# Final RMS norm: mean and epsilon folded into the column-sum matmul, with the last accumulations and transposes reordered

A Trainium2 kernel in Tile, reviewed for correctness before it was run.

## The reference

~~~python
import math
import jax, jax.numpy as jnp
from jax import lax
import numpy as np
D_MODEL = 1024
BATCH = 1
SEQ = 512
DEPTH = 1
DEC_BATCH = 8
DEC_SEQ = 4
PAST_LEN = 4096
PAGE_SIZE = 128
D_RNN = D_MODEL
N_LRU_BLOCKS = 8
LRU_BLOCK = D_RNN // N_LRU_BLOCKS
CONV_LRU = 4
LRU_C = 8.0
N_HEADS = 8
N_KV = 2
HEAD_DIM = D_MODEL // N_HEADS
WINDOW = 128
N_BUCKETS = 32
MAX_EXACT = N_BUCKETS // 2
MAX_DISTANCE = 128
D_FF = 4 * D_MODEL
CONV_FF = 3
EPS = 1e-6
Q_COLS = N_HEADS * HEAD_DIM
KV_COLS = N_KV * HEAD_DIM
IN_COLS = D_RNN + Q_COLS + 2 * KV_COLS + 2 * D_MODEL
kernel_name = "hawk_swa_sink_convffn_step"
def _rmsnorm(x, g):
    x32 = x.astype(jnp.float32)
    y = x32 * lax.rsqrt(jnp.mean(x32 * x32, axis=-1, keepdims=True) + EPS) * g.astype(jnp.float32)
    return y.astype(x.dtype)
def _causal_dwconv(x, prev, w, b):
    width = w.shape[0]
    xx = jnp.concatenate([prev.astype(x.dtype), x], axis=1)
    y = lax.conv_general_dilated(xx, w[:, None, :].astype(x.dtype), window_strides=(1,), padding='VALID',
                                 dimension_numbers=('NWC', 'WIO', 'NWC'), feature_group_count=x.shape[-1])
    return y + b.astype(x.dtype), xx[:, -(width - 1):]
def _rg_lru(x, h0, wr, br, wi, bi, lam, pos0):
    B, T, _ = x.shape
    x32 = x.astype(jnp.float32)
    xb = x32.reshape(B, T, N_LRU_BLOCKS, LRU_BLOCK)
    r = jax.nn.sigmoid(jnp.einsum('btnc,ncd->btnd', xb, wr.astype(jnp.float32)).reshape(B, T, D_RNN) + br.astype(jnp.float32))
    i = jax.nn.sigmoid(jnp.einsum('btnc,ncd->btnd', xb, wi.astype(jnp.float32)).reshape(B, T, D_RNN) + bi.astype(jnp.float32))
    log_a = -LRU_C * r * jax.nn.softplus(-lam.astype(jnp.float32))
    a = jnp.exp(log_a)
    mult = jnp.sqrt(jnp.maximum(-jnp.expm1(2.0 * log_a), 0.0))
    pos = pos0 + jnp.arange(T)
    mult = jnp.where((pos == 0)[None, :, None], 1.0, mult)
    bterm = mult * (i * x32)
    bterm = jnp.concatenate([bterm[:, :1] + a[:, :1] * h0.astype(jnp.float32)[:, None], bterm[:, 1:]], axis=1)
    def combine(left, right):
        a1, b1 = left
        a2, b2 = right
        return a1 * a2, a2 * b1 + b2
    _, h = lax.associative_scan(combine, (a, bterm), axis=1)
    return h.astype(x.dtype), h[:, -1]
def _t5_bucket(d):
    n = jnp.maximum(d, 0)
    nf = jnp.maximum(n, 1).astype(jnp.float32)
    large = MAX_EXACT + (jnp.log(nf / MAX_EXACT) / math.log(MAX_DISTANCE / MAX_EXACT)
                         * (N_BUCKETS - MAX_EXACT)).astype(jnp.int32)
    large = jnp.minimum(large, N_BUCKETS - 1)
    return jnp.where(n < MAX_EXACT, n, large)
def _band_attention(qb, kb, vb, d, valid, sink, rel_bias):
    B, N, Tq, H, HD = qb.shape
    Tk = kb.shape[2]
    G = H // N_KV
    qg = qb.reshape(B, N, Tq, N_KV, G, HD)
    s = jnp.einsum('bnqkgd,bnskd->bnkgqs', qg, kb).astype(jnp.float32) * (HD ** -0.5)
    bias = rel_bias.astype(jnp.float32)[_t5_bucket(d)]
    bias = jnp.transpose(bias, (2, 0, 1)).reshape(N_KV, G, Tq, Tk)
    s = jnp.where(valid[None, :, None, None], s + bias, -jnp.inf)
    sk = sink.astype(jnp.float32).reshape(1, 1, N_KV, G, 1, 1)
    m = jnp.maximum(jnp.max(s, axis=-1, keepdims=True), sk)
    p = jnp.exp(s - m)
    p = p / (jnp.sum(p, axis=-1, keepdims=True) + jnp.exp(sk - m))
    o = jnp.einsum('bnkgqs,bnskd->bnqkgd', p.astype(vb.dtype), vb)
    return o.reshape(B, N * Tq, H * HD)
def _mixer(h, lru_h0, lru_conv_prev, k_cache, v_cache, pos0, w_in, conv_w, conv_b, wr, br, wi, bi, lam,
           w_lru_o, w_attn_o, w_out, sink, rel_bias):
    B, T, _ = h.shape
    proj = h @ w_in
    c0 = D_RNN
    c1 = c0 + Q_COLS
    c2 = c1 + KV_COLS
    c3 = c2 + KV_COLS
    xr, q, k, v, g = jnp.split(proj, [c0, c1, c2, c3], axis=-1)
    g_lru, g_attn = jnp.split(g, 2, axis=-1)
    xc, conv_state = _causal_dwconv(xr, lru_conv_prev, conv_w, conv_b)
    lru_out, h_last = _rg_lru(xc, lru_h0, wr, br, wi, bi, lam, pos0)
    q = q.reshape(B, T, N_HEADS, HEAD_DIM)
    k = k.reshape(B, T, N_KV, HEAD_DIM)
    v = v.reshape(B, T, N_KV, HEAD_DIM)
    if k_cache is None:
        nb = T // WINDOW
        qb = q.reshape(B, nb, WINDOW, N_HEADS, HEAD_DIM)
        def blocks(z):
            zpad = jnp.concatenate([jnp.zeros((B, WINDOW) + z.shape[2:], z.dtype), z], axis=1)
            prev = zpad[:, :T].reshape(B, nb, WINDOW, N_KV, HEAD_DIM)
            cur = z.reshape(B, nb, WINDOW, N_KV, HEAD_DIM)
            return jnp.concatenate([prev, cur], axis=2)
        kb, vb = blocks(k), blocks(v)
        d = (jnp.arange(WINDOW)[:, None] + WINDOW) - jnp.arange(2 * WINDOW)[None, :]
        in_band = (d >= 0) & (d < WINDOW)
        key_exists = (jnp.arange(nb)[:, None, None] > 0) | (jnp.arange(2 * WINDOW)[None, None, :] >= WINDOW)
        valid = in_band[None] & key_exists
        attn = _band_attention(qb, kb, vb, d, valid, sink, rel_bias)
        k_state, v_state = k[:, -WINDOW:], v[:, -WINDOW:]
    else:
        kk = jnp.concatenate([k_cache.astype(k.dtype), k], axis=1)
        vv = jnp.concatenate([v_cache.astype(v.dtype), v], axis=1)
        d = (jnp.arange(T)[:, None] + WINDOW) - jnp.arange(WINDOW + T)[None, :]
        valid = ((d >= 0) & (d < WINDOW))[None]
        attn = _band_attention(q[:, None], kk[:, None], vv[:, None], d, valid, sink, rel_bias)
        k_state, v_state = kk[:, -WINDOW:], vv[:, -WINDOW:]
    merged = jax.nn.sigmoid(g_lru) * (lru_out @ w_lru_o) + jax.nn.sigmoid(g_attn) * (attn @ w_attn_o)
    return merged @ w_out, h_last, conv_state, k_state, v_state
def _conv_ffn(h, prev, w_up, conv_w, conv_b, w_down):
    u = h @ w_up
    u, conv_state = _causal_dwconv(u, prev, conv_w, conv_b)
    val, gate = jnp.split(u, 2, axis=-1)
    return (jax.nn.gelu(gate, approximate=True) * val) @ w_down, conv_state
def _layer(x, lru_h0, lru_conv_prev, k_cache, v_cache, ffn_prev, pos0, l,
           norm_mix_pre, norm_mix_post, norm_ffn_pre, norm_ffn_post, w_in, conv_lru_w, conv_lru_b,
           lru_wr, lru_br, lru_wi, lru_bi, lru_lambda, w_lru_o, w_attn_o, w_out, attn_sink, rel_bias,
           w_up, ffn_conv_w, ffn_conv_b, w_down):
    m, h_last, conv_state, k_state, v_state = _mixer(
        _rmsnorm(x, norm_mix_pre[l]), lru_h0, lru_conv_prev, k_cache, v_cache, pos0,
        w_in[l], conv_lru_w[l], conv_lru_b[l], lru_wr[l], lru_br[l], lru_wi[l], lru_bi[l], lru_lambda[l],
        w_lru_o[l], w_attn_o[l], w_out[l], attn_sink[l], rel_bias)
    x = x + _rmsnorm(m, norm_mix_post[l])
    f, ffn_state = _conv_ffn(_rmsnorm(x, norm_ffn_pre[l]), ffn_prev, w_up[l], ffn_conv_w[l], ffn_conv_b[l], w_down[l])
    x = x + _rmsnorm(f, norm_ffn_post[l])
    return x, h_last, conv_state, k_state, v_state, ffn_state
def setup_inputs(seed: int = 0) -> dict:
    key = jax.random.key(seed)
    ks = jax.random.split(key, 32)
    nrm = lambda k, shape, s: s * jax.random.normal(k, shape, jnp.float32)
    u = jax.random.uniform(ks[20], (DEPTH, D_RNN), jnp.float32, 0.9, 0.999)
    sa = u ** (1.0 / LRU_C)
    return {
        "x_prompt": nrm(ks[0], (BATCH, SEQ, D_MODEL), 1.0),
        "x_sample": nrm(ks[1], (DEC_BATCH, DEC_SEQ, D_MODEL), 1.0),
        "state_lru_h": nrm(ks[2], (DEPTH, DEC_BATCH, D_RNN), 0.5),
        "state_lru_conv": nrm(ks[3], (DEPTH, DEC_BATCH, CONV_LRU - 1, D_RNN), 1.0),
        "cache_win_k": nrm(ks[4], (DEPTH, DEC_BATCH, WINDOW, N_KV, HEAD_DIM), 1.0),
        "cache_win_v": nrm(ks[5], (DEPTH, DEC_BATCH, WINDOW, N_KV, HEAD_DIM), 1.0),
        "state_ffn_conv": nrm(ks[6], (DEPTH, DEC_BATCH, CONV_FF - 1, 2 * D_FF), 1.0),
        "norm_mix_pre": 1.0 + nrm(ks[7], (DEPTH, D_MODEL), 0.05),
        "norm_mix_post": 1.0 + nrm(ks[8], (DEPTH, D_MODEL), 0.05),
        "norm_ffn_pre": 1.0 + nrm(ks[9], (DEPTH, D_MODEL), 0.05),
        "norm_ffn_post": 1.0 + nrm(ks[10], (DEPTH, D_MODEL), 0.05),
        "w_in": nrm(ks[11], (DEPTH, D_MODEL, IN_COLS), D_MODEL ** -0.5),
        "conv_lru_w": nrm(ks[12], (DEPTH, CONV_LRU, D_RNN), CONV_LRU ** -0.5),
        "conv_lru_b": nrm(ks[13], (DEPTH, D_RNN), 0.01),
        "lru_wr": nrm(ks[14], (DEPTH, N_LRU_BLOCKS, LRU_BLOCK, LRU_BLOCK), LRU_BLOCK ** -0.5),
        "lru_br": nrm(ks[15], (DEPTH, D_RNN), 0.1),
        "lru_wi": nrm(ks[16], (DEPTH, N_LRU_BLOCKS, LRU_BLOCK, LRU_BLOCK), LRU_BLOCK ** -0.5),
        "lru_bi": nrm(ks[17], (DEPTH, D_RNN), 0.1),
        "lru_lambda": jnp.log(sa) - jnp.log1p(-sa),
        "w_lru_o": nrm(ks[18], (DEPTH, D_RNN, D_MODEL), D_RNN ** -0.5),
        "w_attn_o": nrm(ks[19], (DEPTH, Q_COLS, D_MODEL), Q_COLS ** -0.5),
        "w_out": nrm(ks[21], (DEPTH, D_MODEL, D_MODEL), D_MODEL ** -0.5),
        "attn_sink": nrm(ks[22], (DEPTH, N_HEADS), 1.0),
        "rel_bias": nrm(ks[23], (N_BUCKETS, N_HEADS), 0.5),
        "w_up": nrm(ks[24], (DEPTH, D_MODEL, 2 * D_FF), D_MODEL ** -0.5),
        "ffn_conv_w": nrm(ks[25], (DEPTH, CONV_FF, 2 * D_FF), CONV_FF ** -0.5),
        "ffn_conv_b": nrm(ks[26], (DEPTH, 2 * D_FF), 0.01),
        "w_down": nrm(ks[27], (DEPTH, D_FF, D_MODEL), D_FF ** -0.5),
    }
def reference(x_prompt, x_sample, state_lru_h, state_lru_conv, cache_win_k, cache_win_v, state_ffn_conv,
              norm_mix_pre, norm_mix_post, norm_ffn_pre, norm_ffn_post, w_in, conv_lru_w, conv_lru_b,
              lru_wr, lru_br, lru_wi, lru_bi, lru_lambda, w_lru_o, w_attn_o, w_out, attn_sink, rel_bias,
              w_up, ffn_conv_w, ffn_conv_b, w_down):
    weights = (norm_mix_pre, norm_mix_post, norm_ffn_pre, norm_ffn_post, w_in, conv_lru_w, conv_lru_b,
               lru_wr, lru_br, lru_wi, lru_bi, lru_lambda, w_lru_o, w_attn_o, w_out, attn_sink, rel_bias,
               w_up, ffn_conv_w, ffn_conv_b, w_down)
    bp = x_prompt.shape[0]
    yp, ys = x_prompt, x_sample
    p_h, p_c, p_k, p_v, p_f = [], [], [], [], []
    s_h, s_c, s_k, s_v, s_f = [], [], [], [], []
    for l in range(DEPTH):
        yp, h1, c1, k1, v1, f1 = _layer(
            yp, jnp.zeros((bp, D_RNN), jnp.float32), jnp.zeros((bp, CONV_LRU - 1, D_RNN), yp.dtype),
            None, None, jnp.zeros((bp, CONV_FF - 1, 2 * D_FF), yp.dtype), 0, l, *weights)
        p_h.append(h1); p_c.append(c1); p_k.append(k1); p_v.append(v1); p_f.append(f1)
        ys, h2, c2, k2, v2, f2 = _layer(
            ys, state_lru_h[l], state_lru_conv[l], cache_win_k[l], cache_win_v[l], state_ffn_conv[l],
            PAST_LEN, l, *weights)
        s_h.append(h2); s_c.append(c2); s_k.append(k2); s_v.append(v2); s_f.append(f2)
    return (yp, ys,
            jnp.stack(p_h), jnp.stack(p_c), jnp.stack(p_k), jnp.stack(p_v), jnp.stack(p_f),
            jnp.stack(s_h), jnp.stack(s_c), jnp.stack(s_k), jnp.stack(s_v), jnp.stack(s_f))
_drawn_inputs = setup_inputs
def setup_inputs(seed=0):
    import zlib
    import numpy as np
    out = dict(_drawn_inputs(seed))
    spreads = {}
    factors = {'ffn_conv_b': 6.958}
    for name, (base, spread) in spreads.items():
        noise = np.random.default_rng([zlib.crc32(name.encode()), seed]).standard_normal(out[name].shape)
        drawn = base * np.exp(spread * noise) if base else spread * noise
        out[name] = __import__('jax').numpy.asarray(drawn.astype(out[name].dtype))
    for name, factor in factors.items():
        out[name] = (out[name] * factor).astype(out[name].dtype)
    return out
~~~

## The kernel before

This version passed the check below.

Parts that the change does not touch are left out, as marked.

~~~python
import math
from contextlib import ExitStack
import numpy as np
import concourse.bass as bass
import concourse.tile as tile
from concourse import mybir
from concourse.masks import make_identity
from concourse._compat import with_exitstack
F32 = mybir.dt.float32
F32R = mybir.dt.float32r
AF = mybir.ActivationFunctionType
ALU = mybir.AluOpType
AX = mybir.AxisListType
P = 128
D = 1024
KD = D // P
SEQ = 512
DB = 8
DT = 4
NS = DB * DT
NT = SEQ + NS
HALF = ((0, 256), (256, NT))
HALF2 = ((0, 272), (272, NT))
HN = 272
BP = SEQ - HN
NH = 8
NKV = 2
HD = 128
WIN = 128
NBK = 32
DFF = 4096
FLAT = SEQ + 7 * DB
FLATU = SEQ + 6 * DB
NEG = -1.0e30
EPS = 1e-6
SCALE = HD ** -0.5
SKEY = 2 * WIN + NKV * NS
S_BUFS = 52
W_BUFS = 12
T_BUFS = 10
RAW_BUFS = 5
SLOT = 568
CH = 4
CHAIN = 10
AHEAD = 4
LOADS = 10
DN_LOADS = 5
APART_S = 30
PLACES = (("a12", "p3", "p1", "a22"), ("a12", "p3", "p1"), ("a12", "p3", "p1"), ("a12",))
E_BUFS = 5
RG_APART = 0
APART = ()
DN_BUFS = 2
SUMS = (4, 3)
NORM_TICKS = (3, 1)
E_AHEAD = {3: 1, 4: 2, 5: 3, 6: 5, 7: 7}
YS = (0.5, 0.5)
HP = 150
NSTART = (1, 0.5)
X1_DVE = (5, 7)
YA = (0.5, 0.5)
YB = (0.5, 0.5)
EARLY = 4
PLAIN = 6
GROUP = (16, 17, 18, 19)
ATTN = (13, 15, 16, 18, 20, 21, 23, 25, 27, 28, 30, 32, 34, 36, 38, 40)
SAMPLE = (38, 42)
GA_TICK = 47
WARM = 6
FILL = 3
KV_TICK = 10
FIRST_LATE = 55
GATES = (55, 57, 59, 61, 73, 74, 75, 76)
EXPS = (64, 64, 65, 66, 79, 79, 80, 81)
SCANS = (67, 68, 69, 71, 82, 83, 84, 85)
GL_TICK = 85
# ... lines 77 to 115 left out
def hawk_step(ctx, tc, I, O):
    nc = tc.nc
    act, dve, pool, pe = nc.scalar, nc.vector, nc.gpsimd, nc.tensor
    keep = ctx.enter_context(tc.tile_pool(name="const", bufs=1))
    sp = ctx.enter_context(tc.tile_pool(name="slots", bufs=S_BUFS))
    wp = ctx.enter_context(tc.tile_pool(name="wsplit", bufs=W_BUFS))
    tp = ctx.enter_context(tc.tile_pool(name="temps", bufs=T_BUFS))
    rp = ctx.enter_context(tc.tile_pool(name="raw", bufs=RAW_BUFS))
    smp = ctx.enter_context(tc.tile_pool(name="small", bufs=4))
    psm = ctx.enter_context(tc.tile_pool(name="psm", bufs=3, space=bass.MemoryType.PSUM))
    psx = ctx.enter_context(tc.tile_pool(name="psx", bufs=5, space=bass.MemoryType.PSUM))
    drp = ctx.enter_context(tc.tile_pool(name="scratch", bufs=1, space=bass.MemoryType.DRAM))
    ctx.enter_context(tc.manual_schedule(engines={pe.engine}))
    mixer = ExitStack()
    cp = mixer.enter_context(tc.tile_pool(name="mixer_const", bufs=1))
    mixer.enter_context(tc.manual_schedule(engines={act.engine, dve.engine, pool.engine}))
    def S(name, dt=F32):
        return sp.tile([P, SLOT], dt, tag="s", name=name)
    def T(name, dt=F32):
        return tp.tile([P, FLAT + 4], dt, tag="t", name=name)
    def RAW(name):
        return rp.tile([P, D], F32, tag="raw", name=name)
    def PM(name):
        return psm.tile([P, 512], F32, tag="mm", name=name)
    def PX(name):
        return psx.tile([P, 512], F32, tag="aux", name=name)
    def SM(name, shape, tag="sm"):
        return smp.tile(shape, F32, tag=tag, name=name)
    def f32(ap):
        return ap.bitcast(F32)
    def mm(out, l, r, start, stop):
        pe.matmul(out, l, r, start=start, stop=stop)
    def sub(out, a, b):
        dve.tensor_tensor(out=out, in0=a, in1=b, op=ALU.subtract)
    def mul(out, a, b):
        dve.tensor_tensor(out=out, in0=a, in1=b, op=ALU.mult)
    def add(out, a, b):
        dve.tensor_tensor(out=out, in0=a, in1=b, op=ALU.add)
    def stt(out, a, s_, b, op0, op1):
        dve.scalar_tensor_tensor(out=out, in0=a, scalar=s_, in1=b, op0=op0, op1=op1)
    side, now, serial, late, last = [], [0], [0], [], []
    def start_at(t, gen):
        serial[0] += 1
        side.append([t, serial[0], gen])
    def sides():
        for e in sorted((e for e in side if e[0] <= now[0]), key=lambda e: e[:2]):
            try:
                e[0] = now[0] + (next(e[2]) or 1)
            except StopIteration:
                side.remove(e)
    def tick(target=0, dt=1):
        now[0] += dt
        todo = late[:]
        late.clear()
        split = [wsplit_hi(u) for u in wclaim(target)]
        first = (sides,) if now[0] < FIRST_LATE else ()
        for f in (*first, *todo, *((sides,) if not first else ())):
            f()
        for u in split:
            wsplit_lo(*u)
        for f in last:
            f()
        last.clear()
    def flush():
        while side or late:
            tick()
    ones = keep.tile([P, P], F32, name="ones")
    pool.memset(ones, 1.0)
    ident = keep.tile([P, P], F32, name="ident")
    make_identity(nc, ident)
    epst = keep.tile([P, 1], F32, name="epst")
    pool.memset(epst, EPS)
    w_in, w_up, w_dn = I["w_in"][0], I["w_up"][0], I["w_down"][0]
    def wsrc(key):
        kind = key[0]
        if kind in ("wr", "wi"):
            return I["lru_" + kind][0, 4 * key[1]:4 * key[1] + 4].rearrange("n c d -> c n d")
        w = {"in": w_in, "lo": I["w_lru_o"][0], "ao": I["w_attn_o"][0], "out": I["w_out"][0]}[kind]
        c = key[-1]
        return w[:, c * P:(c + 1) * P].rearrange("(k p) n -> p k n", p=P)
    qkv_order = (*GROUP, *range(8, 16))
    order = [("in", c) for c in qkv_order]
    mix_order = [*range(28, 36), *range(8)]
    order += [("in", c) for c in mix_order[:15]] + [("wg", 0)] + [("in", c) for c in mix_order[15:]]
    order += [("ao", c) for c in range(8)] + [("wg", 1)]
    order += [("in", 20 + c) for c in range(8)]
    order += [("lo", c) for c in range(8)]
    order += [("out", c) for c in range(8)]
    wpos = {k: i for i, k in enumerate(order)}
    in_slots = {("out", c) for c in range(3, 8)}
    wraw, wunits, wnext = {z: None for z in range(4)}, {}, [8]
    def wname(i):
        return "_".join(str(z) for z in order[i])
    def wload(i):
        key = order[i]
        raw = wraw[i] = rp.tile([P, KD, P], F32, tag="raw", name="raw_" + wname(i))
        if key[0] == "wg":
            for z, nme in enumerate(("lru_wr", "lru_wi")):
                nc.sync.dma_start(out=raw[:, 4 * z:4 * z + 4, :],
                                  in_=I[nme][0, 4 * key[1]:4 * key[1] + 4].rearrange("n c d -> c n d"))
        else:
            nc.sync.dma_start(out=raw, in_=wsrc(key))
    def wclaim(target):
        target = min(target, 2 * len(order))
        for i in range(len(wraw), min(len(order), (target + 1) // 2 + 2)):
            if target:
                wload(i)
# ... lines 223 to 225 left out
    def wsplit_hi(un):
        i, u = un // 2, un % 2
        hl = []
        for x in "hl":
# ... lines 230 to 232 left out
            else:
                t_ = wp.tile([P, 4, P], F32R, tag="w", name=f"w{x}{u}_{wname(i)}")
# ... lines 235 to 242 left out
    def gload(q):
        graw[q] = rp.tile([P, 2, 4 * P], F32, tag="raw", name=f"raw_group{q}")
# ... lines 245 to 248 left out
    def ghigh(q, g, copy):
        hl = []
        for x in "hl":
            nm = f"w{x}{g}_group{q}"
            hl.append(wp.tile([P, 4, P], F32R, tag="w", name=nm) if q < 2 else
# ... lines 254 to 266 left out
    class Full:
        def __init__(self, name, half=HALF):
            self.name, self.half, self.t = name, half, {}
        def alloc(self, k):
            new = S if k or self.name not in APART else (lambda nm, dt: cp.tile([P, SLOT], dt, name=nm))
            self.t[k] = (new(f"{self.name}H{k}", F32R), new(f"{self.name}L{k}", F32R))
            return self.t[k]
        def get(self, k, a, j):
            lo, hi = self.half[a]
            return self.t[k][j][:, lo:hi]
    class Pairs:
        half = HALF2
        def __init__(self, name):
            self.name, self.t = name, {}
        def get(self, k, a, j):
            if (k // 2, a) not in self.t:
                self.t[k // 2, a] = [S(f"{self.name}{x}{k // 2}_{a}", F32R) for x in "HL"]
            return self.t[k // 2, a][j][:, (k % 2) * HN:(k % 2 + 1) * HN]
    def mmhalf(ps, key, X, a, ks=range(KD), js=range(3)):
        n = X.half[a][1] - X.half[a][0]
        for j_ in (js,) if len(js) == 3 else [(j,) for j in js]:
            for k in ks:
                for j, (w, x) in enumerate(((0, 0), (0, 1), (1, 0))):
                    if j in j_:
                        mm(ps[:, :n], wpart(key, k, w), X.get(k, a, x), k == 0 and j == 0, k == KD - 1 and j == 2)
    def step(key, X, a, done, target=None, look=2, quick=False):
        ps = PM("pm" + "_".join(str(z) for z in key) + f"_{a}")
        if quick:
            mmhalf(ps, key, X, a, range(4))
# ... lines 296 to 306 left out
    TOK = [(i * P, P, xp[i * P:(i + 1) * P, :]) for i in range(4)] + [(SEQ, NS, xs)]
    rows_a = cp.tile([32, P], F32, name="rows_a")
    warm = keep.tile([P, 1], F32, name="warm")
    act.dma_start(out=rows_a[0:8, :], in_=I["norm_mix_pre"].rearrange("o (k p) -> (o k) p", p=P))
    act.activation(warm, epst, AF.Sqrt)
    xt = {}
    def xload(i, z):
# ... lines 314 to 321 left out
    relx = cp.tile([NBK + 1, NH], F32, name="relx")
# ... lines 323 to 340 left out
    pv = keep.tile([P, 96], F32, name="pv")
    pw = PX("ps_warm")
    ps0 = PX("ps_rows_a0")
    def warm_up(n):
        for z in range(n):
            mm(pw[:, (z % 4) * P:(z % 4 + 1) * P], ones, ones, True, True)
    warm_up(WARM)
    pe.transpose(ps0[:, 0:8], rows_a[0:8, :], ident[0:8, 0:8])
    G_PRE, G_POST, G_FPRE, G_FPOST, C_W, C_B, C_BR, C_BI, C_LAM = 0, 8, 16, 24, 32, 64, 72, 80, 88
    dve.tensor_copy(pv[:, 0:8], ps0[:, 0:8])
    def newton_rstd(r, v, s_, sq):
        act.activation(s_, sq, AF.Sqrt, scale=1.0 / D, bias=epst)
        dve.tensor_scalar(v, sq, 1.0 / D, EPS, ALU.mult, ALU.add)
        dve.reciprocal(r, s_)
        mul(s_, r, r)
        stt(s_, s_, -0.5, v, ALU.mult, ALU.mult)
        stt(r, s_, 1.5, r, ALU.add, ALU.mult)
    h = Full("h")
    for k in range(KD):
        h.alloc(k)
    sq4 = cp.tile([P, 4, 5], F32, name="sq4")
    dve.memset(sq4[:, 0, :], 1.0)
    dve.memset(sq4[:, 1:4, :], 0.0)
    ss = cp.tile([P, 4, 5], F32, name="ss")
    rsc = cp.tile([P, 4], F32, name="rsc")
    dg_x = T("dg_x")
    rep = cp.tile([P, NT], F32, name="rep")
    xtd = drp.tile([KD, P, NT], F32, name="xtd")
# ... lines 369 to 383 left out
    def hsplit(k, a, ps):
        g = pv[:, G_PRE + k:G_PRE + k + 1]
        act.activation(h.get(k, a, 0), ps, AF.Copy, scale=g)
        stt(h.get(k, a, 1), ps, g, f32(h.get(k, a, 0)), ALU.mult, ALU.subtract)
    kept_x = []
    def xkeep(ks, lo, hi, src, copy):
# ... lines 390 to 403 left out
    def highs(q):
        for z in range(2):
            k = 2 * q + z
            act.activation(h.get(k, 0, 0), pta[q][:, z * 256:(z + 1) * 256], AF.Copy,
                           scale=pv[:, G_PRE + k:G_PRE + k + 1])
    def lows(q):
        for z in range(2):
            k = 2 * q + z
            stt(h.get(k, 0, 1), pta[q][:, z * 256:(z + 1) * 256], pv[:, G_PRE + k:G_PRE + k + 1],
                f32(h.get(k, 0, 0)), ALU.mult, ALU.subtract)
    def keep_a(q):
        xkeep(slice(2 * q, 2 * q + 2), 0, 256, pta[q][:, 0:512], act.copy if q % 2 else dve.tensor_copy)
    ptb = {}
    def keep_b(k):
        xkeep(slice(k, k + 1), 256, NT, ptb.pop(k)[:, :288], act.copy if k % 2 else dve.tensor_copy)
    def trans_b(ks, keep=True):
        for k in ks:
            ps = ptb[k] = PX(f"ps_tb{k}")
            for i in (2, 3, 4):
                pe.transpose(ps[:, (i - 2) * P:(i - 1) * P], xtile(i, k), ident)
            hsplit(k, 1, ps[:, :288])
        if keep:
            keep_bs(ks)
    def keep_bs(ks):
# ... lines 428 to 436 left out
    def row_scales():
        last.append(lambda: xsquares(0))
        yield 3
        for i in (1, 2):
            last.append(lambda i=i: xsquares(i))
            yield
        last.extend(lambda i=i: xsquares(i) for i in (3, 4))
        last.append(roots)
        yield 2
        px = [PX(f"ps_rep{a}") for a in range(2)]
        for a in range(2):
            mm(px[a][:, 0:HN], ones, dg_x[:, a * HN:(a + 1) * HN], True, True)
        for a in range(2):
            act.copy(rep[:, a * HN:(a + 1) * HN], px[a][:, 0:HN])
    rows_b = cp.tile([64, P], F32, name="rows_b")
    fv = keep.tile([P, 256], F32, name="fv")
    rows_f = cp.tile([P, 2, P], F32, name="rows_f")
    cc = cp.tile([P, 8], F32, name="cc")
    cneg = cp.tile([P, 8], F32, name="cneg")
    la = cp.tile([P, 8], F32, name="la")
    lz = cp.tile([P, 8], F32, name="lz")
    lz2 = cp.tile([P, 8], F32, name="lz2")
    st_rows = []
    stT = cp.tile([P, KD, 32], F32, name="stT")
    def params():
# ... lines 462 to 475 left out
        act.activation(la, lam, AF.Abs)
        act.activation(la, la, AF.Exp, scale=-1.0)
        dve.tensor_scalar(lz, la, 2.0, None, ALU.add)
        dve.reciprocal(lz, lz)
# ... lines 480 to 494 left out
    sinkb = cp.tile([P, NH], F32, name="sinkb")
    sink8 = cp.tile([NH, 1], F32, name="sink8")
    hsel = cp.tile([NH, P], F32, name="hsel")
    sinkr = cp.tile([P, 1], F32, name="sinkr")
    lt = cp.tile([P, DB // 2, NH, DT], F32, name="lt")
    rel4 = cp.tile([P, NH], F32, name="rel4")
    biasS = cp.tile([P, 2, SKEY], F32, name="biasS")
    rscr = drp.tile([NH, 3 * WIN], F32, name="rscr")
    rrep = drp.tile([NH, P, 3 * WIN], F32, name="rrep")
# ... lines 504 to 522 left out
    def attn_tables():
        ps = PX("ps_ohp")
        mm(ps[:NH, 0:3 * WIN], relx, ohp, True, True)
        yield
        rvec = T("rvec")[:NH, 0:3 * WIN]
# ... lines 528 to 532 left out
    def sample_tables():
# ... lines 534 to 544 left out
        ps = PX("ps_bs")
        mm(ps[:, 0:SKEY], lt.rearrange("p b h t -> p (b h t)"), ohs, True, True)
        mm(ps[:, 384:385], hsel, sink8, True, True)
        yield
        dve.tensor_copy(sinkr, ps[:, 384:385])
# ... lines 550 to 563 left out
    qs = cp.tile([P, DB, NH, DT], F32, name="qs")
    kn = cp.tile([P, NKV, NS], F32, name="kn")
    vn = cp.tile([P, NKV, NS], F32, name="vn")
    Q, K, V, A = Full("q"), Full("k"), Full("v"), Full("a")
    def split_ps(X, k, a, ps):
        n = HALF[a][1] - HALF[a][0]
        act.activation(X.get(k, a, 0), ps[:, :n], AF.Copy)
        sub(X.get(k, a, 1), ps[:, :n], f32(X.get(k, a, 0)))
    def q_done(hd, a, ps):
# ... lines 573 to 575 left out
        if a == 1:
            mul(qs[:, :, hd, :], ps[:, 256:288].rearrange("p (b t) -> p b t", b=DB),
                rep[:, SEQ:NT].rearrange("p (b t) -> p b t", b=DB))
    kvt = {}
    def k_out(kv, t_):
        px = PX(f"pk{kv}")
        pe.transpose(px[:, 0:P], t_[:, 384:512], ident)
        yield
        ko = SM(f"kout{kv}", [P, P])
        dve.tensor_copy(ko, px[:, 0:P])
        pool.dma_start(out=O["p_win_k"][0, 0, :, kv, :], in_=ko)
        yield
    def kv_done(kv, a, ps, nm, scaled):
        lo, hi = HALF[a]
        if a == 0:
            kvt[nm, kv] = T(f"{nm}{kv}")
        t_ = kvt[nm, kv]
        act.activation(t_[:, lo:hi], ps[:, :hi - lo], AF.Copy)
        if a == 1:
            def scale():
                mul(t_[:, 0:NT], t_[:, 0:NT], rep)
                scaled(kv, t_)
# ... lines 598 to 693 left out
    vnt = cp.tile([NKV * NS, HD], F32, name="vnt")
# ... lines 695 to 776 left out
    stage = cp.tile([P, KD, 36], F32, name="stage")
    L = Full("l", HALF2)
# ... lines 779 to 808 left out
    def gates(c):
# ... lines 810 to 812 left out
        rg[c] = cp.tile([P, SLOT], F32, name=f"rg{c}") if c < RG_APART else S(f"rg{c}")
# ... lines 814 to 863 left out
    def lru_states():
        o_t = rp.tile([36, D], F32, tag="raw", name="lru_rows")
# ... lines 866 to 904 left out
    def first_group():
        accs = [(PX if z == 3 else PM)(f"pm_group{z}") for z in range(4)]
        def prod(q, z, js):
            mmhalf(accs[z], order[z], h, 0, (2 * q, 2 * q + 1), js)
        def splits(q):
# ... lines 910 to 1001 left out
    M = Pairs("m")
# ... lines 1003 to 1016 left out
    mixer.close()
    def stats(acc, nch, nm, more=None):
        ps = PX("pst_" + nm)
        for z in range(nch):
# ... lines 1021 to 1033 left out
    def spread(dg, n, nm):
        rep = PX("rep_" + nm)
        mm(rep[:, :n], ones, dg[:, :n], True, True)
        return rep
    def sq_sum(acc, src, n, first, nm):
        if first:
            act.activation(acc[:, :n], src, AF.Square)
# ... lines 1041 to 1046 left out
    fp = ctx.enter_context(tc.tile_pool(name="ffn", bufs=1))
    pd = ctx.enter_context(tc.tile_pool(name="rawdn", bufs=DN_BUFS))
    trans = ExitStack()
    npool = trans.enter_context(tc.tile_pool(name="norm2", bufs=1))
    parts = {}
    def part_pool(which):
        if not parts:
            trans.close()
            parts["e"] = ctx.enter_context(tc.tile_pool(name="parts", bufs=E_BUFS))
            parts["p"] = ctx.enter_context(tc.tile_pool(name="psums", bufs=2))
        return parts[which]
    def EP(name):
        return part_pool("e").tile([P, HN], F32, tag="e", name=name)
    B = {}
# ... lines 1061 to 1071 left out
    x1d = drp.tile([KD, P, NT], F32, name="x1d")
# ... lines 1073 to 1076 left out
    def norm_chain(a, acc):
# ... lines 1078 to 1124 left out
        with tc.high_priority(offset=HP):
            rep = spread(dg, n, f"f{a}")
            def normed(c, dst):
                stt(dst, x1[c][:, lo:hi], pv[:, G_FPRE + c:G_FPRE + c + 1], rep[:, :n], ALU.mult, ALU.mult)
            def first(k2):
                return h2f[k2][:, 0:2 * HN]
            if a == 0:
# ... lines 1132 to 1145 left out
            for k2 in range(5):
                if k2 < 4:
                    n2[k2] = npool.tile([P, 2 * HN], F32, name=f"h2t{k2}")
# ... lines 1149 to 1159 left out
            for k in range(2):
                sub(first(k), first(k), second(k))
                stt(t2[k], first(k), -1.0, second(2 + k), ALU.mult, ALU.subtract)
                yield 0.5
            for k in range(2):
                add(first(2 + k), first(2 + k), t2[k])
                yield 0.5
            high("t2", lambda k: t2[k])
# ... lines 1168 to 1170 left out
            for k in range(2):
                sub(second(k), second(k), second(2 + k))
                yield 0.5
            for nm, src in (("t3", second), ("t1", first), ("t4", lambda k: first(2 + k))):
                high(nm, src)
                yield 0.5
                low(nm, src)
                yield 0.5
    def out_done(c, acc):
        def f(a, ps):
# ... lines 1181 to 1186 left out
            with tc.high_priority(offset=4 * HP):
                sq_sum(acc, ps[:, :n], n, False, f"wo{a}_{c}")
                act.activation(mt[c][:, lo:hi], ps[:, :n], AF.Copy)
        return f
    QL = 32 // CH - 1
    XOF = {"a11": "b11", "a12": "b21", "p2": "t2", "p3": "t3", "p1": "t1", "p4": "b22", "a22": "t4"}
# ... lines 1193 to 1196 left out
    for p_ in range(EARLY, 32):
# ... lines 1198 to 1203 left out
        for x in todo_:
            plan.append(x)
            ready[p_] = len(plan) + CHAIN + 3
            due += x in places
            while due and halves_ and len(plan) >= ready.get(CH * halves_[0][1] + CH - 1, len(plan) + 1):
                plan.append(halves_.pop(0))
                due -= 1
    plan += halves_
    apart = {x[1] for x, y in zip(plan, plan[1:]) if x[0] == "s" and x[2] == "p1" and y[0] == "s"}
    units = [("e", early[z + y], u) for z in range(0, len(early), 2) for u in range(2) for y in range(2)]
    nearly = len(units)
    units += [x[:3] for x in plan if x[0] == "s" or x[3] == 0] + [("dn", QL, c) for c in range(8)]
    raws, usplit, used = {}, {}, [0, 0, 0, 0]
# ... lines 1217 to 1224 left out
    def load(key, eng=nc.sync):
# ... lines 1226 to 1228 left out
        if key[0] == "dn" and key[1] == QL:
            c = key[2] // 2 * 2
            both = rp.tile([P, CH, 2 * P], F32, tag="raw", name=nm)
# ... lines 1232 to 1234 left out
            return
        if key[2] == "s" and key[1] >= APART_S:
            raws[key] = [S(f"{nm}{z}")[:, 0:512].rearrange("p (k n) -> p k n", k=4) for z in range(2)]
            src = w_up[:, key[1] * P:(key[1] + 1) * P].rearrange("(z k p) n -> z p k n", z=2, p=P)
# ... lines 1239 to 1241 left out
        if key[0] == "dn":
            _, q, c = key
            raws[key] = raw = (S(nm)[:, 0:512].rearrange("p (k n) -> p k n", k=CH) if q == QL - 1 and c > 4 else
                               pd.tile([P, CH, P], F32, tag="d", name=nm))
            src = w_dn[q * CH * P:(q + 1) * CH * P, c * P:(c + 1) * P]
        else:
            raws[key] = raw = rp.tile([P, KD, P], F32, tag="raw", name=nm)
# ... lines 1249 to 1262 left out
    def sums(p_, part):
        w = {nm: source(("s", p_, nm)) for nm in ("p1", "p2", "p4", "a22")}
        if part == 0:
            raws["p3", p_] = part_pool("p").tile([P, 4, P], F32, tag="p", name=f"p3_{p_}")
# ... lines 1267 to 1271 left out
    def do_high(key):
        src, hl = source(key), []
        for x in "hl":
            nm = f"w{x}_" + "_".join(str(z) for z in key)
            if key[0] == "dn" and key[1] == QL or key[0] == "e" and units.index(key) >= W_BUFS // 2:
                t_ = S(nm, F32R)[:, 0:512].rearrange("p (k n) -> p k n", k=4)
            else:
                t_ = wp.tile([P, 4, P], F32R, tag="w", name=nm)
# ... lines 1280 to 1282 left out
    def do_low(key):
        hl, src = usplit[key]
        sub(hl[1], src, f32(hl[0]))
        usplit[key] = hl
    sumq = sorted((i - SUMS[part], key[1], part) for i, key in enumerate(units) for part in range(2)
                  if key[0] == "s" and key[2] == "p2")
    def ahead(n, lag=1):
        def upto_(z, m, f):
            while used[z] < min(m, len(units)):
                f(units[used[z]])
                used[z] += 1
        upto_(3, n + DN_LOADS, lambda key: [load(r) for r in needs(key) if key[0] == "dn"])
        upto_(0, n + LOADS, lambda key: [load(r) for r in needs(key) if key[0] != "dn"])
        while used[2] < min(n, len(units)):
            m = used[2] + 1
            upto_(2, m, do_high)
            upto_(1, m - lag, do_low)
        upto_(1, n - lag, do_low)
        while sumq and sumq[0][0] <= n + 1:
            sums(*sumq.pop(0)[1:])
    at = [0]
# ... lines 1304 to 1306 left out
    sfT = fp.tile([P, KD, 16, 8], F32, name="sfT")
    stage_p = fp.tile([P, KD, 2, 8], F32, name="stage_p")
# ... lines 1309 to 1317 left out
    for a in range(2):
        acc = T(f"acc{a}")
        for c in range(8):
            step(("out", c), M, a, out_done(c, acc), target=upto(("out", c), 1, 3), quick=True)
            if (a, c) == (0, 2):
                sf_rows.append(RAW("sf_rows"))
                nc.sync.dma_start(out=sf_rows[0], in_=I["state_ffn_conv"].rearrange("o b i (m n) -> (o b i m) n", n=D))
            if (a, c) == (0, 6):
                ffn_prev()
            if a == 1 and c >= 3:
                ahead(E_AHEAD[c], 0)
        start_at(now[0] + NSTART[a], norm_chain(a, acc))
    def round_(dt=0.5):
        tick(0, dt)
    def product(ps, ws, nm, start, stop):
        for k in range(4):
            wh, wl = (ws[j][:, k, :] for j in range(2))
            xh, xl = operand(nm, k, 0), operand(nm, k, 1)
            for i, (w, x) in enumerate(((wh, xh), (wh, xl), (wl, xh))):
                pe.matmul(ps[:, :HN], w, x, start=start and k == 0 and i == 0, stop=stop and k == 3 and i == 2,
                          skip_group_check=True)
    ut = {}
    def utile(j):
# ... lines 1341 to 1355 left out
    def tap(j, t):
        u = ut[j]
        if t == 0:
            yt[j] = T(f"uc{j}")
            act.activation(yt[j][:, 0:FLATU], u[:, 0:FLATU], AF.Copy, scale=fv[:, j:j + 1])
        else:
            y = yt[j][:, 0:FLATU]
            stt(y, u[:, t:t + FLATU], fv[:, 64 * t + j:64 * t + j + 1], y, ALU.mult, ALU.add)
    yt, zt = {}, {}
    F = Full("f")
    def glu(p_, stage_):
        yv, yg = yt[p_], yt[32 + p_]
        if stage_ == 0:
            act.activation(yg[:, 0:FLATU], yg[:, 0:FLATU], AF.Gelu_apprx_tanh, bias=fv[:, 224 + p_:225 + p_])
        elif stage_ == 1:
            bv = fv[:, 192 + p_:193 + p_]
            z = zt[p_] = T(f"z{p_}")
            stt(z[:, 0:SEQ], yv[:, 0:SEQ], bv, yg[:, 0:SEQ], ALU.add, ALU.mult)
            vv = [samples(y_)[:, :, 0:4] for y_ in (yv, yg)]
            stt(z[:, SEQ:NT].rearrange("p (b t) -> p b t", b=DB), vv[0], bv, vv[1], ALU.add, ALU.mult)
        elif stage_ == 2:
            act.activation(F.alloc(p_)[0][:, 0:NT], zt[p_][:, 0:NT], AF.Copy)
# ... lines 1378 to 1380 left out
    turn, todo = [0], {}
    def later(k, f, *args):
        todo.setdefault(turn[0] + k, []).append(lambda: f(*args))
    def result(f, *args):
# ... lines 1385 to 1398 left out
    def plain_done(j, a, ps):
# ... lines 1400 to 1414 left out
        for k, f, *args in chain:
            later(k, f, *args)
    def plain(kind, j, u, a):
        if u == 0:
# ... lines 1419 to 1423 left out
    def pair(p_, nm):
        jv, jg = p_, 32 + p_
        ps, e = pst.setdefault(p_, {}), e_.setdefault(p_, {})
        bank = {"a11": "x", "a12": "z", "p2": "x", "p3": "y", "p1": "x", "p4": "w" if p_ in apart else "x",
                "a22": "y"}[nm]
        start = bank not in ps
        if start:
            ps[bank] = PX(f"pu{bank}_{p_}")
        product(ps[bank], usplit["s", p_, nm], XOF[nm], start, nm in ("a12", "p4", "a22") or bank == "x" and nm == "p1" and p_ in apart)
        z = ps[bank][:, :HN]
        def taken(nm_):
            e[nm_] = EP(f"{nm_}_{p_}")
# ... lines 1436 to 1457 left out
        if nm == "a22":
            for k, f, *args in ((1, tap, jv, 0), (2, tap, jv, 1), (2, tap, jg, 0), (3, tap, jv, 2), (4, tap, jg, 1),
                                (5, tap, jg, 2), (6, glu, p_, 0), (7, glu, p_, 1), (8, glu, p_, 2), (9, glu, p_, 3)):
                later(k + 3 if k >= 8 and p_ % CH == CH - 1 and p_ < 31 else k, f, *args)
    ft, xtok = {}, {}
    def down(q, c, a, done, mid=None):
        lo, hi = HALF[a]
        ps = PM(f"pmdn_{q}_{c}_{a}")
        for k in range(CH):
            if k == CH // 2 and mid is not None:
                mid()
            wh, wl = (usplit["dn", q, c][j][:, k, :] for j in range(2))
            xh, xl = (F.get(q * CH + k, a, j) for j in range(2))
            mm(ps[:, :hi - lo], wh, xh, k == 0, False)
            mm(ps[:, :hi - lo], wh, xl, False, False)
            mm(ps[:, :hi - lo], wl, xh, False, k == CH - 1)
        result(done, a, ps)
    def down_done(q, c):
        def f(a, ps):
            lo, hi = HALF[a]
            if q == 0:
                if a == 0:
# ... lines 1480 to 1516 left out
    order_.enter_context(tc.manual_schedule(engines={act.engine, dve.engine}))
    for z in range(0, len(early), 2):
        for u in range(2):
            for j in early[z:z + 2]:
                plain("e", j, u, 0)
                slot(1, int(at[0] + 1 + AHEAD < nearly), nearly)
    at[0], s_ = nearly - AHEAD, 0
    for j in early:
        for u in range(2):
            plain("e", j, u, 1)
            s_ += 1
            slot(s_ <= AHEAD, int(s_ < AHEAD))
    for i, x in enumerate(plan):
        if x[0] == "s":
            pair(*x[1:])
            slot()
        elif x[0] == "q":
            plain(*x)
            slot(x[3])
        else:
            _, q, c, a = x
            down(q, c, a, down_done(q, c))
            slot(a)
        if x == ("s", APART_S - 2, "p3"):
            load(("up", APART_S, "s"), act)
        if x in (("s", 31, "a12"), ("s", 31, "a22")):
            for c in range(0, 4) if x[2] == "a12" else range(4, 8):
                load(("dn", QL, c))
        if i == len(plan) - 8:
            start_at(now[0] + 1, x1_again())
            start_at(now[0] + 3, ffn_states())
    yp, ys = O["y_p"][0], O["y_s"].rearrange("b t d -> (b t) d")
    acc3, sq3 = [T(f"acc3{a}") for a in range(2)], [{}, {}]
    lo1, n1 = HALF[1][0], HALF[1][1] - HALF[1][0]
    def last_done(c):
        def f(a, ps):
            lo, hi = HALF[a]
            n = hi - lo
            f_ = ft[c][:, lo:hi]
            add(f_, f_, ps[:, :n])
            if c >= 2:
                add(acc3[a][:, :n], acc3[a][:, :n], sq3[a][c - 1][:, :n])
            sq3[a][c] = acc3[a] if c == 0 else T(f"sq_ft{a}_{c}")
            act.activation(sq3[a][c][:, :n], f_, AF.Square)
            if c == 0 and n % P:
                pool.memset(sq3[a][c][:, n:n + P - n % P], 0.0)
            if a == 0:
                act.activation(f_, f_, AF.Copy, scale=pv[:, G_FPOST + c:G_FPOST + c + 1])
            elif c == 7:
                add(acc3[1][:, :n], acc3[1][:, :n], sq3[1][7][:, :n])
        return f
    def last_sums(a, nch, ps):
        ts = (acc3[1],) if a else (acc3[0], sq3[0][7])
        for j, t_ in enumerate(ts):
            for z in range(nch):
                mm(ps[:, z:z + 1], t_[:, z * P:(z + 1) * P], ones[:, 0:1], j == 0 and z == 0,
                   j == len(ts) - 1 and z == nch - 1)
        st = SM(f"nst_o{a}", [P, 3, 4], "nst")
        v, r, s_ = (st[:, z, :nch] for z in range(3))
        act.activation(s_, ps[:, :nch], AF.Sqrt, scale=1.0 / D, bias=epst)
        return v, r, s_, ps[:, :nch]
    def last_newton(v, r, s_, sq):
        dve.tensor_scalar(v, sq, 1.0 / D, EPS, ALU.mult, ALU.add)
        dve.reciprocal(r, s_)
        mul(s_, r, r)
        stt(s_, s_, -0.5, v, ALU.mult, ALU.mult)
        stt(r, s_, 1.5, r, ALU.add, ALU.mult)
        return r
    fin = {}
    def b_sums():
        fin["b"] = last_sums(1, 3, PX("pst_o1"))
    def b_scale():
        fin["dg"] = diag(last_newton(*fin["b"]), n1, "o1")
    def b_spread():
        fin["rep"] = spread(fin["dg"], n1, "o1")
    def b_norm(c):
        f_ = ft[c][:, lo1:lo1 + n1]
        stt(f_, f_, pv[:, G_FPOST + c:G_FPOST + c + 1], fin["rep"][:, :n1], ALU.mult, ALU.mult)
        pool.tensor_tensor(out=f_, in0=f_, in1=x1r[c][:, lo1:lo1 + n1], op=ALU.add)
    def rows(i, kk, bank):
        t0, nn, _ = TOK[i]
        px = fin[i, kk] = bank(f"pyo{i}_{kk}")
        for j in range(4):
            pe.transpose(px[:nn, j * P:(j + 1) * P], ft[4 * kk + j][:, t0:t0 + nn], ident)
    def b_out(i, kk, copy=act.copy):
        t0, nn, _ = TOK[i]
        o = S(f"yo{i}_{kk}")[:nn, 0:512]
        copy(o, fin[i, kk][:nn, :])
        if i < 4:
            nc.sync.dma_start(out=yp[t0:t0 + nn, kk * 512:(kk + 1) * 512], in_=o)
        else:
            fin["o", kk] = o
    def a_out(i, kk, r):
        o = xtok[i, kk][:, 0:512]
        if (i, kk) == (1, 1):
            t_ = S("yo_a")[:, 0:512]
            act.activation(t_, fin[i, kk], AF.Copy, scale=r[:, i:i + 1])
            pool.tensor_tensor(out=o, in0=o, in1=t_, op=ALU.add)
        else:
            stt(o, fin[i, kk], r[:, i:i + 1], o, ALU.mult, ALU.add)
        nc.sync.dma_start(out=yp[i * P:(i + 1) * P, kk * 512:kk * 512 + 512], in_=o)
    for a in (1, 0):
        for c in range(8):
            down(QL, c, a, last_done(c), b_sums if (a, c) == (0, 1) else None)
            if a == 0:
                for k, f, *args in {0: ((1, b_scale),),
                                    2: ((0, b_spread), *((1, b_norm, c_) for c_ in range(4))),
                                    4: ((1, b_norm, 4), (1, b_norm, 5)), 5: ((1, b_norm, 6), (1, b_norm, 7),
                                        (0, rows, 2, 0, PX), (0, rows, 3, 0, PX), (1, b_out, 2, 0), (1, b_out, 3, 0))
                                    }.get(c, ()):
                    later(k, f, *args)
            slot()
    for i in (2, 3):
        rows(i, 1, PX)
    while todo:
        slot(0)
    b_out(2, 1, dve.tensor_copy)
    fin["a"] = last_sums(0, 2, PM("pst_o0"))
    b_out(3, 1)
    rows(0, 0, PM)
    r = last_newton(*fin["a"])
    rows(1, 1, PX)
    rows(1, 0, PM)
    a_out(0, 0, r)
    rows(0, 1, PX)
    a_out(1, 0, r)
    a_out(1, 1, r)
    for kk in range(2):
        rows(4, kk, PX)
    for kk in range(2):
        b_out(4, kk)
    a_out(0, 1, r)
    for kk in range(2):
        act.dma_start(out=ys[:, kk * 512:(kk + 1) * 512], in_=fin["o", kk])
    order_.close()
_INS = ["x_prompt", "x_sample", "state_lru_h", "state_lru_conv", "cache_win_k", "cache_win_v", "state_ffn_conv",
        "norm_mix_pre", "norm_mix_post", "norm_ffn_pre", "norm_ffn_post", "w_in", "conv_lru_w", "conv_lru_b",
        "lru_wr", "lru_br", "lru_wi", "lru_bi", "lru_lambda", "w_lru_o", "w_attn_o", "w_out", "attn_sink",
        "rel_bias", "w_up", "ffn_conv_w", "ffn_conv_b", "w_down"]
_OUTS = [("y_p", (1, 512, 1024)), ("y_s", (8, 4, 1024)), ("p_lru_h", (1, 1, 1024)), ("p_lru_conv", (1, 1, 3, 1024)),
         ("p_win_k", (1, 1, 128, 2, 128)), ("p_win_v", (1, 1, 128, 2, 128)), ("p_ffn_conv", (1, 1, 2, 8192)),
         ("s_lru_h", (1, 8, 1024)), ("s_lru_conv", (1, 8, 3, 1024)), ("s_win_k", (1, 8, 128, 2, 128)),
         ("s_win_v", (1, 8, 128, 2, 128)), ("s_ffn_conv", (1, 8, 2, 8192))]
def kernel(**inputs):
    import concourse.bacc as _bacc
    from concourse.bass_utils import run_bass_kernel_spmd as _run
    nc = _bacc.Bacc("TRN2", target_bir_lowering=False, num_devices=1)
    arrays, I, O = {}, {}, {}
    for name in _INS:
        a = np.ascontiguousarray(inputs[name])
        arrays[f"in_{name}_dram"] = a
        I[name] = nc.dram_tensor(f"in_{name}_dram", a.shape, mybir.dt.from_np(a.dtype), kind="ExternalInput").ap()
    for name, a in _shape_constants().items():
        arrays[f"in_{name}_dram"] = a
        I[name] = nc.dram_tensor(f"in_{name}_dram", a.shape, mybir.dt.from_np(a.dtype), kind="ExternalInput").ap()
    for i, (name, shape) in enumerate(_OUTS):
        O[name] = nc.dram_tensor(f"out_{i}_dram", shape, F32, kind="ExternalOutput").ap()
    with tile.TileContext(nc) as tc:
        hawk_step(tc, I, O)
    r = _run(nc, [arrays], core_ids=[0])
    return tuple(r.results[0][f"out_{i}_dram"] for i in range(len(_OUTS)))
~~~

## The change

The change shortens the chain after the last down projection. A constant column `mean` of -0.5/D replaces the ones column, and epsilon is added once into the square sums as EPS\*D/P per partition, so the matmul delivers -0.5\*(mean square + eps) directly. The Newton step can then read that value from PSUM without a separate scale-and-add. For the first half, the square sums accumulate through deferred `last_acc` calls, and the sums over `acc3[0]` are issued before those over `sq3[0][7]`, with transposes of token tile 3 placed between them.

~~~diff
--- before.py
+++ after.py
@@ -184,8 +184,10 @@
     ident = keep.tile([P, P], F32, name="ident")
     make_identity(nc, ident)
     epst = keep.tile([P, 1], F32, name="epst")
     pool.memset(epst, EPS)
+    mean = keep.tile([P, 1], F32, name="mean")
+    pool.memset(mean, -0.5 / D)
     w_in, w_up, w_dn = I["w_in"][0], I["w_up"][0], I["w_down"][0]
     def wsrc(key):
         kind = key[0]
         if kind in ("wr", "wi"):
@@ -1553,51 +1555,58 @@
             lo, hi = HALF[a]
             n = hi - lo
             f_ = ft[c][:, lo:hi]
             add(f_, f_, ps[:, :n])
-            if c >= 2:
-                add(acc3[a][:, :n], acc3[a][:, :n], sq3[a][c - 1][:, :n])
+            if a and c >= 2:
+                last_acc(a, c - 1)
             sq3[a][c] = acc3[a] if c == 0 else T(f"sq_ft{a}_{c}")
             act.activation(sq3[a][c][:, :n], f_, AF.Square)
             if c == 0 and n % P:
-                pool.memset(sq3[a][c][:, n:n + P - n % P], 0.0)
+                pool.memset(sq3[a][c][:, n:n + P - n % P], EPS * D / P)
             if a == 0:
                 act.activation(f_, f_, AF.Copy, scale=pv[:, G_FPOST + c:G_FPOST + c + 1])
             elif c == 7:
-                add(acc3[1][:, :n], acc3[1][:, :n], sq3[1][7][:, :n])
+                last_acc(a, 7)
         return f
-    def last_sums(a, nch, ps):
-        ts = (acc3[1],) if a else (acc3[0], sq3[0][7])
-        for j, t_ in enumerate(ts):
-            for z in range(nch):
-                mm(ps[:, z:z + 1], t_[:, z * P:(z + 1) * P], ones[:, 0:1], j == 0 and z == 0,
-                   j == len(ts) - 1 and z == nch - 1)
-        st = SM(f"nst_o{a}", [P, 3, 4], "nst")
-        v, r, s_ = (st[:, z, :nch] for z in range(3))
-        act.activation(s_, ps[:, :nch], AF.Sqrt, scale=1.0 / D, bias=epst)
-        return v, r, s_, ps[:, :nch]
-    def last_newton(v, r, s_, sq):
-        dve.tensor_scalar(v, sq, 1.0 / D, EPS, ALU.mult, ALU.add)
+    def last_acc(a, c):
+        n = HALF[a][1] - HALF[a][0]
+        if c == 1:
+            stt(acc3[a][:, :n], acc3[a][:, :n], EPS * D / P, sq3[a][c][:, :n], ALU.add, ALU.add)
+        else:
+            add(acc3[a][:, :n], acc3[a][:, :n], sq3[a][c][:, :n])
+    def last_sums(ps, t_, nch, first, last):
+        for z in range(nch):
+            mm(ps[:, z:z + 1], t_[:, z * P:(z + 1) * P], mean, first and z == 0, last and z == nch - 1)
+    def last_root(a, nch, ps):
+        st = SM(f"nst_o{a}", [P, 2, 4], "nst")
+        r, s_ = (st[:, z, :nch] for z in range(2))
+        act.activation(s_, ps[:, :nch], AF.Sqrt, scale=-2.0)
+        return r, s_, ps[:, :nch]
+    def last_newton(r, s_, half):
         dve.reciprocal(r, s_)
         mul(s_, r, r)
-        stt(s_, s_, -0.5, v, ALU.mult, ALU.mult)
+        mul(s_, s_, half)
         stt(r, s_, 1.5, r, ALU.add, ALU.mult)
         return r
     fin = {}
     def b_sums():
-        fin["b"] = last_sums(1, 3, PX("pst_o1"))
+        ps = PX("pst_o1")
+        last_sums(ps, acc3[1], 3, True, True)
+        fin["b"] = last_root(1, 3, ps)
     def b_scale():
         fin["dg"] = diag(last_newton(*fin["b"]), n1, "o1")
     def b_spread():
         fin["rep"] = spread(fin["dg"], n1, "o1")
     def b_norm(c):
         f_ = ft[c][:, lo1:lo1 + n1]
         stt(f_, f_, pv[:, G_FPOST + c:G_FPOST + c + 1], fin["rep"][:, :n1], ALU.mult, ALU.mult)
         pool.tensor_tensor(out=f_, in0=f_, in1=x1r[c][:, lo1:lo1 + n1], op=ALU.add)
-    def rows(i, kk, bank):
+    def rows(i, kk, bank, js=range(4)):
         t0, nn, _ = TOK[i]
-        px = fin[i, kk] = bank(f"pyo{i}_{kk}")
-        for j in range(4):
+        if 0 in js:
+            fin[i, kk] = bank(f"pyo{i}_{kk}")
+        px = fin[i, kk]
+        for j in js:
             pe.transpose(px[:nn, j * P:(j + 1) * P], ft[4 * kk + j][:, t0:t0 + nn], ident)
     def b_out(i, kk, copy=act.copy):
         t0, nn, _ = TOK[i]
         o = S(f"yo{i}_{kk}")[:nn, 0:512]
@@ -1624,15 +1633,21 @@
                                     4: ((1, b_norm, 4), (1, b_norm, 5)), 5: ((1, b_norm, 6), (1, b_norm, 7),
                                         (0, rows, 2, 0, PX), (0, rows, 3, 0, PX), (1, b_out, 2, 0), (1, b_out, 3, 0))
                                     }.get(c, ()):
                     later(k, f, *args)
+                if 1 <= c <= 6:
+                    later(1, last_acc, 0, c)
             slot()
-    for i in (2, 3):
-        rows(i, 1, PX)
+    rows(2, 1, PX)
     while todo:
         slot(0)
+    ps = PM("pst_o0")
+    last_sums(ps, acc3[0], 2, True, False)
+    rows(3, 1, PX, (0, 1))
+    last_sums(ps, sq3[0][7], 2, False, True)
+    fin["a"] = last_root(0, 2, ps)
+    rows(3, 1, PX, (2, 3))
     b_out(2, 1, dve.tensor_copy)
-    fin["a"] = last_sums(0, 2, PM("pst_o0"))
     b_out(3, 1)
     rows(0, 0, PM)
     r = last_newton(*fin["a"])
     rows(1, 1, PX)
~~~

## The check

The check is the build for the chip, then a run in the instruction-level simulator with its race detector on. The run must end, and the outputs must be finite and agree with the reference within bounds. The ways it can end:

A. it passes
B. a data race: two accesses to the same memory (SBUF, PSUM or DRAM) that nothing orders, a PSUM bank conflict among them
C. a semaphore race: a wait that different increments can meet, or an increment or clear that is not ordered with a wait and can change what the wait sees
D. deadlock or hang: instructions wait on each other for ever, whether the build finds the cycle, the simulator stops, or the run times out
E. NaN or inf turns up in an output or on the way
F. wrong values: finite, but they differ from the reference by more than the check allows
G. a read of memory that was never written or still holds another tile's data, or an access out of bounds
H. the build refuses the kernel: no space, an operand or instruction that the hardware rules do not allow, or a check of the builder such as low-precision accumulation
I. the chip stops the program with an error

## The review, before the run

**Algebra of the new norm.** `mean` holds -0.5/1024 = -2^-11, an exact power of two. `last_acc` at c == 1 adds EPS\*D/P = 8e-6 to every partition. Over 128 partitions this gives 1.024e-3, and times -2^-11 it is -5e-7 = -0.5\*EPS. The PSUM column is therefore -0.5\*v with v = mean square + eps. `AF.Sqrt, scale=-2.0` gives sqrt(v), with a positive argument. Newton: `mul(s_, r, r)`, then `mul(s_, s_, half)` gives -0.5\*v\*r². The final `stt(r, s_, 1.5, r, ...)` is the old step.

**Epsilon applied exactly once.**
- For a = 1, `last_done(2)` calls `last_acc(1, 1)`, c = 3..7 add squares 2..6, and the `c == 7` branch adds 7.
- For a = 0, `later(1, last_acc, 0, c)` covers c = 1..6. Square 7 enters as the second matmul operand, `sq3[0][7]`.

**Padding.** With n = 288 the third chunk reads columns 256:384. The memset fills 288:384 with 8e-6, and `last_acc` touches only `:n`. A padded column therefore gives v = 1e-6 and r = 1000, both finite. With n = 256 there is no pad.

**Order of the deferred adds (least trusted, because `result` and `slot` are hidden).** `last_acc(0, c)` needs `sq3[0][c]`, which `last_done(c)` creates.
- The version that passed calls `b_sums` in the middle of `down(QL, 1, 0)` and needs `last_done(7)` for a = 1 by then. Only two slots lie between, so the delay of `result` is at most one turn.
- With delay 0, `last_done(c)` runs a turn earlier.
- With delay 1, `down` queues it before the new `later` call, so it comes first in the same list.
- `last_acc(0, 6)` runs in the slot of c = 7, before the final sums.
- `later` binds its arguments, so there is no late-binding error.

**PSUM flags.** For a = 0 the matmul order in the bank is unchanged: acc z=0 (start), acc z=1, sq7 z=0, sq7 z=1 (stop). The transposes between them write a PX bank while `pst_o0` is a PM bank, so their flags cannot clear its bits. `first_group` already interleaves accumulation groups over several banks. The Trainium skill's PSUM page says a start clears the whole bank's bits and later writes without it overwrite or add. That gives the right sum here.

**PSUM slots.** PM needs `pst_o0`, `pyo0_0` and `pyo1_0`, which is three of three once the down tiles are consumed. PX first writes keep their order: `pyo2_1`, `pyo3_1`, `pyo1_1`, `pyo0_1`. `rows(3, 1, PX, (2, 3))` reuses `fin[3, 1]` set by the `(0, 1)` call, and `b_out(3, 1)` comes after both.

**Bank access.** ACT reads `ps` for the root. DVE reads `half` only after `reciprocal(r, s_)`, which depends on that root. `mul` has one PSUM input.

**Deadlock.** PE waits for `last_acc(0, 6)` on DVE, which waits for ACT's square 6. Neither waits for later PE work. Temps have 10 slots; the accumulators and two or three squares fit easily.

**Call shapes.** `last_root` returns three values and `last_newton` takes three, in both callers. `r` has columns 0 and 1 for `a_out`. A default bias with `AF.Sqrt` already occurs in `act.activation(warm, epst, AF.Sqrt)`.

**Space.** `mean` adds one tiny constant tile, about 32 bytes per partition with padding. The visible pools come to roughly 190 KB before the phase pools, and some allocations are hidden. A build refusal is unlikely but is the main leftover.

**Initialisation.** `mean` is set by `pool.memset` at the start, and Tile orders the PE reads after it.

Chances: A 93%, B 1%, C 0.5%, D 1%, E 0.5%, F 1.5%, G 0.5%, H 1.5%, I 0.5%.

Forecast: A

## The result

The version passed the check.

## An earlier try

An earlier version of this change produced NaN or inf:

~~~text
NonfiniteError: nst_o1_13432 has 96 nonfinite elements, 25%
~~~

From that version to this one:

~~~diff
--- before.py
+++ after.py
@@ -1555,19 +1555,19 @@
             lo, hi = HALF[a]
             n = hi - lo
             f_ = ft[c][:, lo:hi]
             add(f_, f_, ps[:, :n])
             if a and c >= 2:
                 last_acc(a, c - 1)
             sq3[a][c] = acc3[a] if c == 0 else T(f"sq_ft{a}_{c}")
             act.activation(sq3[a][c][:, :n], f_, AF.Square)
             if c == 0 and n % P:
-                pool.memset(sq3[a][c][:, n:n + P - n % P], 0.0)
+                pool.memset(sq3[a][c][:, n:n + P - n % P], EPS * D / P)
             if a == 0:
                 act.activation(f_, f_, AF.Copy, scale=pv[:, G_FPOST + c:G_FPOST + c + 1])
             elif c == 7:
                 last_acc(a, 7)
         return f
     def last_acc(a, c):
         n = HALF[a][1] - HALF[a][0]
         if c == 1:
             stt(acc3[a][:, :n], acc3[a][:, :n], EPS * D / P, sq3[a][c][:, :n], ALU.add, ALU.add)
~~~

## Which parts matter

Each of these was run through the same check:

- the change without its part at lines 1557 to 1558 (from `if c >= 2:`) of the kernel before: gave wrong values ("output 0 (1, 512, 1024): relative error 9.941e-02 (under 2e-2 is asked for); farthest at (0, 232, 745): -4.752951145172119 for -5.962190628051758 / output 1 (8, 4, 1024): relative error 1.212e-06 (under 2e-2 is asked for); farthest at (1, 3, 537): 3.3898587226867676 for 3.3898491859436035 / output 2 (1, 1, 1024): relative error 1.721e-06 (under 2e-2 is asked for); farthest at (0, 0, 697): -1.2252322435379028 for -1.2252217531204224")
- the change without its part at lines 1562 to 1562 (from `pool.memset(sq3[a][c][:, n:n + P - n % P], 0.0)`) of the kernel before: produced NaN or inf ("NonfiniteError: nst_o1_13432 has 96 nonfinite elements, 25%")

## Why

**The padding of the second half decided the earlier try.** `HALF[1]` is 288 tokens wide, so `n % P` is 32 and the third matmul chunk reads columns 256:384. Of its 128 tokens, 32 are real and 96 are pad. In the kernel before, `bias=epst` in the Sqrt gave a zero pad the root of EPS, so zero was safe there.

The change drops that bias and moves epsilon into the square sums. `last_acc` adds it only over `:n`, so the pad must carry its own:

`pool.memset(sq3[a][c][:, n:n + P - n % P], EPS * D / P)`

The value is 1e-6\*1024/128 = 8e-6. Summed over 128 partitions and times -0.5/1024 it gives -5e-7, hence v = 1e-6 and r = 1000.

With 0.0 instead, the column is zero, its root is zero and `dve.reciprocal(r, s_)` has no finite result. Both the earlier try and the run with that line left out report "nst_o1_13432 has 96 nonfinite elements, 25%". The count fits: a [128, 3] result has 384 elements, and the 96 pad tokens are a quarter.

**Each square must be added once.** For the first half the adds now come from `later(1, last_acc, 0, c)`, c = 1 to 6. The old immediate add had to go, hence `if a and c >= 2:`. With the old condition and body kept, squares 1 to 6 entered `acc3[0]` twice. The sum then holds about 14 squares where 8 belong, so the normalised term shrinks to roughly sqrt(8/14), or 0.76, of its size. That run failed with relative error 9.941e-02 in output 0, farthest at row 232, inside the first half. Output 1, whose tokens lie in the second half, was at 1.212e-06.

**Order of the deferred adds.** `last_acc(0, c)` uses `sq3[0][c]`, which `last_done(c)` creates. `while todo: slot(0)` drains the queue before `last_sums(ps, acc3[0], 2, True, False)` is traced, so every add precedes those matmuls in code order and Tile orders them by data. The body of `result` is not printed. The pass shows the order is adequate.

**The accumulation group.** `pst_o0` gets one `start`, on the first `acc3[0]` chunk. The `sq3[0][7]` chunks follow without it and add. The transposes placed between write `pyo3_1`, a tile of the other PSUM pool, so they cannot clear those bits. In the same bank they could; the Trainium skill's PSUM page says a start clears the written-bits of a whole bank in the quadrants it writes.

**The Newton step.** `half` is -0.5\*v, so `mul(s_, s_, half)` gives the -0.5\*v\*r² that the old `stt` produced. `scale=-2.0` makes the argument of Sqrt positive. A sign slip in `mean` or the scale would put a negative number under the root (not run).

**Not settled.** Epsilon on real tokens is not tested by these bounds. In the run with the old add kept, the second half also never reached `last_acc(1, 1)`, so its 288 real columns had no epsilon, yet output 1 stayed at 1.212e-06. Nor is it shown whether the nonfinite pad values would have reached an output; `diag` is left out and that run stops at the statistics tile.

## On a chip

The pass leaves open how accurate Sqrt is on the chip, since the Trainium skill's ScalarE page describes it as a table fit with a loose error budget; the Newton step in `last_newton` corrects a small error in the root. The pass says nothing measured about whether the reordering saves time. Nothing shown is a chip run.

## The review in hindsight

The forecast was right, and the step that mattered was the padding paragraph. It counted that "the third chunk reads columns 256:384", saw that `last_acc` touches only `:n`, and worked the pad through to v = 1e-6 and r = 1000. That is exactly the place where the earlier try failed.

The second check that counted was the list under "Epsilon applied exactly once", which follows squares 1 to 7 through both halves. It lists the adds of the first half but does not name the condition `if a and c >= 2:`, without which the left-out run added squares 1 to 6 twice.

The review put its least trust in the order of the deferred adds. That was reasonable with `result` and `slot` mostly hidden, but no run shown failed there. One shorter argument was available for the final sums: `while todo: slot(0)` empties the queue before them, whatever the delay of `result`, provided that `result` queues in `todo`, which is not printed.

## What to carry to other kernels

When an epsilon moves from a late bias into the data, follow every lane that the bias used to protect, padding included. A zero pad that was harmless under `bias=epst` became a reciprocal of zero here.

When an accumulation moves to a deferred queue, list each term with the one call that adds it, and check that the old call is gone for exactly those cases. A pass within the bounds does not prove that a small epsilon is applied.
